# A change to a kernel

A Trainium2 kernel in raw Bass. Each change is traced through the code before it is run; then its result is given, and at the end why.

## The inputs

From the reference program:

~~~python
D_MODEL = 1024
BATCH = 1
SEQ = 256
DEPTH = 2
DEC_BATCH = 8
DEC_SEQ = 4
PAST_LEN = 2048
PAGE_SIZE = 128
SSD_HEAD_DIM = 64
SSD_INNER = D_MODEL
SSD_HEADS = SSD_INNER // SSD_HEAD_DIM
SSD_GROUPS = 2
SSD_HPG = SSD_HEADS // SSD_GROUPS
SSD_STATE = 128
SSD_CONV = 4
SSD_CHUNK = 128
SSD_CONV_DIM = SSD_INNER + 2 * SSD_GROUPS * SSD_STATE
SSD_IN = SSD_INNER + SSD_CONV_DIM + SSD_HEADS
RWKV_HEAD_DIM = 64
RWKV_DIM = D_MODEL
RWKV_HEADS = RWKV_DIM // RWKV_HEAD_DIM
RWKV_DECAY_LORA = 64
RWKV_A_LORA = 64
RWKV_GATE_LORA = 128
RWKV_IN = 3 * RWKV_DIM + RWKV_DECAY_LORA + RWKV_A_LORA + RWKV_GATE_LORA
RWKV_LN_EPS = 64e-5
MLA_HEADS = 8
MLA_NOPE = 128
MLA_ROPE = 64
MLA_QK = MLA_NOPE + MLA_ROPE
MLA_V = 128
MLA_Q_RANK = 512
MLA_KV_RANK = 256
MLA_IN = MLA_Q_RANK + MLA_KV_RANK + MLA_ROPE
MLA_OUT = MLA_HEADS * MLA_V
ROPE_BASE = 10000.0
Q_BLOCK = 128
IN_DIM = SSD_IN + RWKV_IN + MLA_IN
N_BRANCH = 3
D_FF = 2816
FFN_CONV = 3
NORM_EPS = 1e-6
~~~

The reference program's inputs, by name, type and shape:

~~~text
x_prompt: float32 [1, 256, 1024]
x_sample: float32 [8, 4, 1024]
cache_kv_latent: float32 [2, 160, 128, 256]
cache_k_rope: float32 [2, 160, 128, 64]
page_table: int32 [8, 16]
state_ssm: float32 [2, 8, 16, 64, 128]
state_ssm_conv: float32 [2, 8, 3, 1536]
state_rwkv: float32 [2, 8, 16, 64, 64]
state_rwkv_shift: float32 [2, 8, 3328]
state_ffn_conv: float32 [2, 8, 2, 5632]
norm_mix_g: float32 [2, 1024]
w_in: float32 [2, 1024, 6736]
ssd_conv_w: float32 [2, 4, 1536]
ssd_conv_b: float32 [2, 1536]
ssd_dt_bias: float32 [2, 16]
ssd_a_log: float32 [2, 16]
ssd_d: float32 [2, 16]
ssd_norm_g: float32 [2, 1024]
rwkv_shift_mu: float32 [2, 3328]
rwkv_w0: float32 [2, 1024]
rwkv_w_up: float32 [2, 64, 1024]
rwkv_a0: float32 [2, 1024]
rwkv_a_up: float32 [2, 64, 1024]
rwkv_g_up: float32 [2, 128, 1024]
rwkv_k_k: float32 [2, 1024]
rwkv_k_a: float32 [2, 1024]
rwkv_r_k: float32 [2, 16, 64]
rwkv_ln_g: float32 [2, 1024]
rwkv_ln_b: float32 [2, 1024]
mla_q_a_g: float32 [2, 512]
mla_w_q_b: float32 [2, 512, 8, 192]
mla_kv_a_g: float32 [2, 256]
mla_w_kb: float32 [2, 256, 8, 128]
mla_w_vb: float32 [2, 256, 8, 128]
mla_q_norm_g: float32 [2, 192]
mla_k_norm_g: float32 [2, 192]
w_gate: float32 [2, 1024, 3072]
b_gate: float32 [2, 3072]
w_o_ssd: float32 [2, 1024, 1024]
w_o_rwkv: float32 [2, 1024, 1024]
w_o_mla: float32 [2, 1024, 1024]
w_out: float32 [2, 1024, 1024]
norm_ffn_g: float32 [2, 1024]
ffn_w_up: float32 [2, 1024, 5632]
ffn_conv_w: float32 [2, 3, 5632]
ffn_conv_b: float32 [2, 5632]
ffn_w_down: float32 [2, 2816, 1024]
~~~

## The kernel

This version passes the check below. Parts that the changes do not touch are left out, as marked.

~~~python
from contextlib import ExitStack
import numpy as np
import concourse.bass as bass
from concourse import mybir
F32 = mybir.dt.float32
I32 = mybir.dt.int32
F32R = mybir.dt.float32r
ALU = mybir.AluOpType
ACT = mybir.ActivationFunctionType
AX = mybir.AxisListType
ds = bass.ds
P = 128
D = 1024
DT = D // P
SEQ = 256
DEPTH = 2
NB = 8
NS = 4
NSAM = NB * NS
T = SEQ + NSAM
# ... lines 21 to 28 left out
RT = RWKV_IN // P
HEADS, NOPE, ROPE, QRANK, KVRANK = 8, 128, 64, 512, 256
QK = NOPE + ROPE
D_FF = 2816
FT = D_FF // P
# ... lines 34 to 39 left out
RING = 3
BANK = 512
# ... lines 42 to 50 left out
PCOL = {}
# ... lines 52 to 66 left out
def const_array():
# ... lines 68 to 93 left out
    inv = np.float32(10000.0) ** (-np.arange(32, dtype=np.float32) / np.float32(32))
    cos, sin = np.zeros((P, 96), np.float32), np.zeros((P, 96), np.float32)
    for n, (first, rows) in enumerate(TOK):
# ... lines 97 to 111 left out
    def __init__(self, eng, sem, base=0):
        self.eng, self.sem, self.base, self.n = eng, sem, base, 0
# ... lines 114 to 120 left out
    def col(self, name, j=0, n=None, rows=P):
        at, width = CCOL[name]
        return self.const[0:rows, at + j:at + (width if n is None else j + n)]
# ... lines 124 to 126 left out
    def ldram(self, name):
        a = self.d[name]
        names = "abcdefg"[:len(a.shape) - 1]
        s = a[ds(self.layer, 1)]
        sp = " ".join(names)
        first = f"(l {names[0]})" if names else "l"
        return s.rearrange(f"l {sp} -> {first} {' '.join(names[1:])}")
class Stage:
# ... lines 135 to 143 left out
    def sem(self, name):
        s = self.nc.alloc_semaphore(name + self.tag)
        self.sems.append(s)
        return s
    def sb(self, name, shape, dt=F32):
        return self.ctx.enter_context(self.nc.sbuf_tensor(name + self.tag, shape, dt))
    def ps(self, name, shape, dt=F32):
        return self.ctx.enter_context(self.nc.psum_tensor(name + self.tag, shape, dt))
    def adopt(self, sems):
        self.sems += sems
# ... lines 154 to 171 left out
def load_x(nc, k):
    with Stage(nc) as st:
        x_tm = st.sb("x_tm", [P, 3, D])
        banks = st.ps("x_banks", [P, 8, BANK])
        loaded, transposed, copied = st.sem("x_loaded"), st.sem("x_transposed"), st.sem("x_copied")
# ... lines 177 to 204 left out
def round_unit(nc, act, ring, heads, loaded, multiplied, rounded, turn, slot, first, per=16, tiles=DT * 2):
    act.wait_ge(loaded[slot], (turn + 1) * per)
    if not first:
        act.wait_ge(multiplied, (turn - 1) * RING + (slot + 1))
    nc.scalar.copy(heads[:, slot, 0:tiles * P], ring[:, slot, 0:tiles * P]).then_inc(rounded, 1)
def rest_unit(ops, eng, ring, heads, rests, rounded, split, turn, slot, tiles=DT * 2):
    eng.wait_ge(rounded, turn * RING + (slot + 1))
    ops.tensor_tensor(rests[:, slot, 0:tiles * P], ring[:, slot, 0:tiles * P],
                            heads[:, slot, 0:tiles * P].bitcast(F32), ALU.subtract).then_inc(split, 1)
def product(nc, out, wh, wl, xh, xl, start, stop):
    nc.tensor.matmul(out, wh, xh, start=start, stop=False)
    nc.tensor.matmul(out, wh, xl, start=False, stop=False)
    return nc.tensor.matmul(out, wl, xh, start=False, stop=stop)
# ... lines 218 to 232 left out
def mla_project(nc, k):
    w = k.ldram("w_in")
    with Stage(nc) as st:
        ring, ring0 = st.sb("mla_w", [P, 3, DT, 256]), st.sb("mla_w_first_rest", [P, 6, 256])
        heads, rests = st.sb("mla_w_heads", [P, 2, DT, 256], F32R), st.sb("mla_w_rests", [P, 2, DT, 256], F32R)
        sq = st.sb("mla_sq", [P, 6, T])
        inv = k.latent_inverse
# ... lines 240 to 246 left out
        banks = st.ps("mla_banks", [P, 8, BANK])
        loaded = [st.sem(f"weights_loaded{i}") for i in range(4)]
# ... lines 249 to 253 left out
        rounded, split, kv_in = st.sem("weights_rounded"), st.sem("weights_split"), st.sem("w_kb_w_vb_loaded")
        made, kept, squared = st.sem("products_made"), st.sem("products_kept"), st.sem("squared")
        summed, inverse, scaled = st.sem("summed"), st.sem("inverse_root"), st.sem("scaled")
# ... lines 257 to 306 left out
                        last = nc.tensor.matmul(banks[:, n, 0:T], k.col("ones"), sq[:, t, :], start=t == t0, stop=t == t1 - 1)
# ... lines 308 to 400 left out
def mla_qkv(nc, k):
    with Stage(nc) as st:
# ... lines 403 to 408 left out
        sq = k.sq
        banks = st.ps("qkv_banks", [P, 8, BANK])
        loaded, step, gathered = st.sem("weights_loaded"), st.sem("dve_step"), st.sem("pages_gathered")
        k_made, v_made, q_made, q_kept, k_kept, v_kept = (st.sem(n) for n in ("k_rows_made", "v_rows_made", "q_rows_made", "q_kept", "k_kept", "v_kept"))
        gain_made, gain_kept = st.sem("gain_made"), st.sem("gain_T_kept")
        k_whole, q_rope, k_squared, q_squared, k_summed, q_summed, inverse, q_normed, k_normed = (st.sem(n) for n in (
            "k_rope_joined", "q_rotated", "k_squared", "q_squared", "k_summed", "q_summed", "inverse_root", "q_normed", "k_normed"))
# ... lines 416 to 430 left out
        with st.block() as block:
# ... lines 432 to 521 left out
            def _(act):
# ... lines 523 to 541 left out
                def norm_queries(n):
# ... lines 543 to 551 left out
                    one = ss[:, n, :, :]
# ... lines 553 to 634 left out
        banks = st.ps("attn_banks", [P, 8, BANK])
# ... lines 636 to 787 left out
def mla_absorb(nc, k):
    with Stage(nc) as st:
        kbT = st.sb("w_kb_T", [P, HEADS, KVRANK])
        sq = st.sb("new_key_sq", [NSAM, HEADS * NOPE])
# ... lines 792 to 794 left out
        banks = st.ps("absorb_banks", [P, 8, BANK])
        turned, t_kept, made, qa_kept = st.sem("kb_turned"), st.sem("kb_T_kept"), st.sem("qa_made"), st.sem("qa_kept")
        new_made, squared, summed, inverse, step = (st.sem(n) for n in ("new_keys_made", "new_squared", "new_summed", "new_inverse", "dve_step"))
        w_heads = st.sem("weight_heads_ready")
# ... lines 799 to 882 left out
def rwkv_sample_pool(nc, k, pool, step):
    c = Chain(pool, step)
    R, W, K, V, KK, KKA = range(6)
# ... lines 886 to 909 left out
def cache_attention(nc, k):
# ... lines 911 to 922 left out
    with Stage(nc) as st:
# ... lines 924 to 938 left out
        top, inv, diag = (reuse(1600 + 32 * n, 1, 32)[:, 0, :] for n in range(3))
        diag = diag[0:32, :]
        kpe_sq = k.samT[:, 0:2, :, :].rearrange("p a b c -> p (a b c)").rearrange("p (j c) -> p j c", c=ROPE)
        sq = st.sb("key_sq", [P, 2, KW + 32])
# ... lines 943 to 955 left out
        turned, headed, t_kept, keyed, scored, squared, summed, taken = (st.sem(n) for n in (
            "page_turned", "page_head_ready", "page_T_ready", "page_keys_made", "page_scored", "page_squared", "page_summed", "page_scores_kept"))
        rope_sq, rope_sum, tot, inverse = (st.sem(n) for n in ("rope_squared", "rope_summed", "sumsq_total", "inverse_root"))
        scaled, topped, top_turned, peaked, spread, shifted, exped = (st.sem(n) for n in (
# ... lines 960 to 979 left out
        with st.block() as block:
# ... lines 981 to 1024 left out
            def _(pe):
# ... lines 1026 to 1046 left out
                def finish(b, slot, at):
# ... lines 1048 to 1056 left out
                        nc.tensor.matmul(mbank[:, 288:320], k.const[0:32, CCOL["ones"][0]:CCOL["ones"][0] + P], diag[:, :],
                                         start=True, stop=True, skip_group_check=True).then_inc(spread, 1)
                    if at in VALUES:
# ... lines 1060 to 1063 left out
                        for j in range(*VALUES[at]):
                            g = j % 4
                            c = lat[:, slot, j, :] if j < PAGES else new_c1[:, :]
                            last = nc.tensor.matmul(mbank[32 * g:32 * g + 32, 0:LW], s[:, slot, j, :], c, start=j < 4, stop=j + 4 >= J,
                                                    skip_group_check=True)
# ... lines 1069 to 1216 left out
def ssd_project(nc, k):
    G, NZ, NX, NU = 2, 4, 6, 10
    ORDER = [NZ, NZ + 1, 0, NZ + 2, NZ + 3, 1, NZ + 4, NZ + 5, 2, 3, NU]
    AT = [ORDER.index(NZ + x) for x in range(NX)]
    W = 3 + SEQ + NB * (3 + NS)
    w = k.ldram("w_in")
    with Stage(nc) as st:
        ring = st.sb("w_ring", [P, RING, DT * G * P])
        heads, rests = st.sb("w_heads", [P, RING, DT * G * P], F32R), st.sb("w_rests", [P, RING, DT * G * P], F32R)
        raw = st.sb("xbc_padded", [P, RING, G, W])
# ... lines 1227 to 1232 left out
        v_ready, inverse, normed, y_out, y_back, y_turned = (st.sem(n) for n in (
            "var_ready", "inverse_root", "y_normed", "y_stored", "y_back", "y_turned"))
        banks = st.ps("ssd_banks", [P, 8, BANK])
        loaded = [st.sem(f"weights_loaded{r}") for r in range(RING)]
        piece_in = [st.sem(f"first_piece_loaded{q}") for q in range(3)]
        piece_rounded, piece_split = st.sem("first_pieces_rounded"), st.sem("first_pieces_split")
        rounded, split = st.sem("weights_rounded"), st.sem("weights_split")
        def piece(buf, q):
            return buf[:, 0, 2 * q * G * P:2 * (q + 1) * G * P]
        made, freed, step = (st.sem(n) for n in ("unit_made", "unit_evacuated", "dve_step"))
# ... lines 1243 to 1248 left out
        with st.block() as block:
# ... lines 1250 to 1270 left out
            def _(pe):
# ... lines 1272 to 1305 left out
                pe.wait_ge(split, NU + 1)
# ... lines 1307 to 1312 left out
            def _(act):
# ... lines 1314 to 1319 left out
                def heads_of(u):
                    round_unit(nc, act, ring, heads, loaded, made, rounded, u // RING, u % RING, u < RING)
# ... lines 1322 to 1324 left out
                act.wait_ge(loaded[0], 16)
                nc.scalar.copy(piece(heads, 3), piece(ring, 3)).then_inc(rounded, 1)
                act.wait_ge(v_ready, 1)
                nc.scalar.activation(stat2[:, :], stat2[:, :], ACT.Ln, bias=k.col("rwkv_eps"), scale=1.0 / 64).then_inc(inverse, 1)
                act.wait_ge(inverse, 1)
                nc.scalar.activation(stat2[:, :], stat2[:, :], ACT.Exp, scale=-0.5).then_inc(inverse, 1)
# ... lines 1331 to 1355 left out
            def _(dve):
# ... lines 1357 to 1364 left out
                for q in range(3):
                    dve.wait_ge(piece_rounded, q + 1)
                    nc.vector.tensor_tensor(piece(rests, q), piece(ring, q), piece(heads, q).bitcast(F32), ALU.subtract).then_inc(piece_split, 1)
                dve.wait_ge(rounded, 1)
                nc.vector.tensor_tensor(piece(rests, 3), piece(ring, 3), piece(heads, 3).bitcast(F32), ALU.subtract).then_inc(split, 1)
# ... lines 1370 to 1372 left out
                nc.vector.tensor_copy(k.o_mla[:, :, SEQ:T], banks[:, 6, 0:HEADS * NSAM].rearrange("p (h c) -> p h c", h=HEADS)).then_inc(v_kept, 1)
                rest_unit(nc.vector, dve, ring, heads, rests, rounded, split, 0, 1)
                def keep_last(x):
                    r, t0 = x % RING, 2 * x
                    c(nc.vector.tensor_copy(sample[:, r, :, :, 0:3], k.sconv_T[:, t0:t0 + 2, :].rearrange("p g (b j) -> p g b j", j=3)))
                    dve.wait_ge(freed, AT[x] + 1)
                    nc.vector.tensor_copy(last_T[:, t0:t0 + 2, 0:3], raw[:, r, :, SEQ:SEQ + 3]).then_inc(kept, 1)
                    nc.vector.tensor_copy(last_T[:, t0:t0 + 2, 3:27].rearrange("p g (b j) -> p g b j", j=3), sample[:, r, :, :, NS:NS + 3]).then_inc(kept, 1)
                def convolve(x):
                    r, t0 = x % RING, 2 * x
# ... lines 1383 to 1396 left out
                for x in range(NX):
                    for u in range(max(2, 2 * x + 1), min(2 * x + 3, NU + 1)):
                        rest_unit(nc.vector, dve, ring, heads, rests, rounded, split, u // RING, u % RING)
                    if x == 3:
                        dve.wait_ge(y_turned, 1)
                        for t in range(DT):
                            last = nc.vector.tensor_scalar(k.o_rwkv[:, t, SEQ:T], banks[:, 7, t * NSAM:(t + 1) * NSAM],
                                                           k.par("rwkv_ln_g", t), k.par("rwkv_ln_b", t), ALU.mult, ALU.add)
                        c(last)
                        c(nc.vector.tensor_tensor(k.o_rwkv[:, :, SEQ:T], k.o_rwkv[:, :, SEQ:T], k.sam_bonus[:, :, :], ALU.add))
                        nc.vector.tensor_tensor(k.o_rwkv[:, :, SEQ:T], k.o_rwkv[:, :, SEQ:T], k.sam_gate[:, :, :], ALU.mult)
# ... lines 1408 to 1410 left out
                        keep_last(x + 1)
                    convolve(x)
def merge(nc, k):
    N = 3 * DT
# ... lines 1415 to 1425 stand in the diff
        made, gated, joined, step = (st.sem(n) for n in ("unit_made", "gate_ready", "unit_joined", "dve_step"))
        branches = (("w_o_rwkv", k.o_rwkv, 1), ("w_o_mla", k.o_mla, 2), ("w_o_ssd", k.yT, 0))
        sq, inv = merged, gate
        squared, summed, inverse, y_ready = (st.sem(n) for n in ("squared", "squares_summed", "inverse_root", "ssd_normed"))
# ... lines 1430 to 1437 left out
        with st.block() as block:
            @block.sync
            def _(sp):
                for u in range(NU):
                    r = u % RING
                    if u >= RING:
                        sp.wait_ge(split, u - RING + 1)
                    for g in range(2):
                        if u < N:
                            br, d = u // DT, u % DT
                            src = wg[:, gate_tile(u) * P:(gate_tile(u) + 1) * P] if g == 0 else k.ldram(branches[br][0])[:, d * P:(d + 1) * P]
                        else:
                            d = 2 * (u - N) + g
                            src = k.ldram("w_out")[:, d * P:(d + 1) * P]
                        if u == 0:
                            for half in range(2):
                                q = 2 * g + half
                                sp.dma_start(piece(ring, q).rearrange("p (t n) -> p t n", n=P),
                                             src[half * HALF:(half + 1) * HALF].rearrange("(t p) n -> p t n", p=P)).then_inc(loaded[0] if g else piece_in[q], 16)
# ... lines 1457 to 1464 stand in the diff
                        last = nc.tensor.matmul(banks[:, 6 + g, 0:T], k.col("ones"), sq[:, 4 * g + t, :], start=t == 0, stop=t == 3)
                    last.then_inc(summed, 1)
                for u in range(NU):
                    r, br = u % RING, u // DT
                    if u == 3:
                        pe.wait_ge(inverse, 2)
                    if u:
                        pe.wait_ge(split, u + 1)
                    if u >= 4:
                        pe.wait_ge(joined, u - 3)
                    for g in range(2):
                        if u == 0 and g == 1:
                            pe.wait_ge(split, 1)
                        if g == 0 and u < N:
                            xh, xl = k.hh, k.hl
                        else:
                            if u % DT == 0:
                                pe.wait_ge(out_split, br + 1 if br < 3 else 3 + DT)
                            xh, xl = oh[:, br % 2, :, :], ol[:, br % 2, :, :]
                        for t in range(DT):
                            if u == 0 and g == 0 and t % 4 == 0:
                                pe.wait_ge(piece_split, t // 4 + 1)
                            c = slice((g * DT + t) * P, (g * DT + t + 1) * P)
# ... lines 1488 to 1493 stand in the diff
                    if u < NU:
                        round_unit(nc, act, ring, heads, loaded, made, rounded, u // RING, u % RING, u < RING, per=32)
                for g in range(2):
                    nc.scalar.activation(sq[:, 4 * g:4 * g + 4, :], k.yT[:, 4 * g:4 * g + 4, :], ACT.Square).then_inc(squared, 1)
# ... lines 1498 to 1500 left out
                act.wait_ge(loaded[0], 32)
                nc.scalar.copy(heads[:, 0, 2 * HALF:4 * HALF], ring[:, 0, 2 * HALF:4 * HALF]).then_inc(rounded, 1)
                nc.scalar.copy(oh[:, 0, :, :], branches[0][1][:, :, :]).then_inc(out_rounded, 1)
                heads_of(1)
                for g in range(2):
                    act.wait_ge(summed, g + 1)
                    nc.scalar.activation(inv[:, g, :], banks[:, 6 + g, 0:T], ACT.Ln, bias=k.col("eps"), scale=1.0 / 512).then_inc(inverse, 1)
                act.wait_ge(inverse, 2)
                nc.scalar.activation(inv[:, :, :], inv[:, :, :], ACT.Exp, scale=-0.5).then_inc(inverse, 1)
                for u in range(N):
# ... lines 1511 to 1516 left out
                    heads_of(u + 2)
# ... lines 1518 to 1520 left out
                    if u >= 2:
                        act.wait_ge(joined, u - 1)
                    nc.scalar.activation(gate[:, u % 2, :], banks[:, 2 * (u % 4), 0:T], ACT.Sigmoid, bias=k.par("b_gate", gate_tile(u))).then_inc(gated, 1)
                    if u >= 2 * DT + 1:
                        act.wait_ge(joined, u)
                        nc.scalar.copy(oh[:, 1, u - 1 - 2 * DT, :], merged[:, u - 1 - 2 * DT, :]).then_inc(out_rounded, 1)
                act.wait_ge(joined, N)
# ... lines 1528 to 1533 stand in the diff
                def rests_of(u):
                    if u < NU:
                        rest_unit(nc.vector, dve, ring, heads, rests, rounded, split, u // RING, u % RING)
                def merged_rest(d):
                    dve.wait_ge(out_rounded, 3 + d + 1)
                    nc.vector.tensor_tensor(ol[:, 1, d, :], merged[:, d, :], oh[:, 1, d, :].bitcast(F32), ALU.subtract).then_inc(out_split, 1)
                for q in range(2):
                    dve.wait_ge(piece_rounded, q + 1)
                    nc.vector.tensor_tensor(piece(rests, q), piece(ring, q), piece(heads, q).bitcast(F32), ALU.subtract).then_inc(piece_split, 1)
                dve.wait_ge(rounded, 1)
                nc.vector.tensor_tensor(rests[:, 0, 2 * HALF:4 * HALF], ring[:, 0, 2 * HALF:4 * HALF],
                                        heads[:, 0, 2 * HALF:4 * HALF].bitcast(F32), ALU.subtract).then_inc(split, 1)
                dve.wait_ge(out_rounded, 1)
                nc.vector.tensor_tensor(ol[:, 0, :, :], branches[0][1][:, :, :], oh[:, 0, :, :].bitcast(F32), ALU.subtract).then_inc(out_split, 1)
                rests_of(1)
# ... lines 1549 to 1552 left out
                for u in range(N):
                    d = u % DT
                    if u in SPLIT_AT:
                        br = SPLIT_AT[u]
                        dve.wait_ge(out_rounded, br + 1)
                        nc.vector.tensor_tensor(ol[:, br % 2, :, :], branches[br][1][:, :, :], oh[:, br % 2, :, :].bitcast(F32), ALU.subtract).then_inc(out_split, 1)
                    rests_of(u + 2)
# ... lines 1560 to 1563 left out
                    if u < DT:
                        nc.vector.tensor_tensor(merged[:, d, :], ps, gate[:, u % 2, :], ALU.mult).then_inc(joined, 1)
                    else:
                        c(nc.vector.tensor_tensor(term[:, :], ps, gate[:, u % 2, :], ALU.mult))
                        nc.vector.tensor_tensor(merged[:, d, :], merged[:, d, :], term[:, :], ALU.add).then_inc(joined, 1)
                        dve.wait_ge(joined, u + 1)
                for d in (DT - 2, DT - 1):
# ... lines 1571 to 1576 stand in the diff
def ffn(nc, k):
    W = 2 + SEQ + NB * (2 + NS)
# ... lines 1579 to 1605 stand in the diff
        last2 = last_T[:, :, :].rearrange("p (g t) c -> p g t c", g=2)
        state2 = k.fconv_T[:, :, :].rearrange("p (g t) c -> p g t c", g=2)
        def down(u):
            return ((0, 0), (1, 0), (0, 1), (1, 1))[u - FT] if u < FT + 4 else ((u - FT) // 2, (u - FT) % 2)
        with st.block() as block:
# ... lines 1611 to 1632 stand in the diff
                        pe.wait_ge(freed, (i - 1) * RING + r + 1)
                    for g in range(2):
                        for t in range(DT):
# ... lines 1636 to 1642 stand in the diff
                for u in range(FT, FT + ND):
                    r, (d, half) = u % RING, down(u)
                    if d == 0:
                        pe.wait_ge(act_split, FT if half else HT)
                    pe.wait_ge(split, u + 1)
                    if d >= 2 and half == 0:
# ... lines 1649 to 1655 stand in the diff
                        q = u - FT - 1
                        pe.wait_ge(freed, FT)
                        if q >= 6:
                            pe.wait_ge(rows_kept, q - 5)
                        for i in range(4):
# ... lines 1661 to 1663 left out
            def _(act):
                def silu(u, r):
                    act.wait_ge(convolved, u + 1)
                    nc.scalar.activation(gate[:, r, 0:W - 2], acc[:, r, 0, 0:W - 2], ACT.Silu).then_inc(silu_done, 1)
                def round_product(u, r):
# ... lines 1669 to 1678 stand in the diff
                    u = i * RING + r
                    if isinstance(i, int) and u + 2 >= FT:
                        heads_of(*ahead(i, r), tiles=HT)
                    else:
                        heads_of(*ahead(i, r))
# ... lines 1684 to 1687 left out
                    nc.scalar.copy(raw[:, r, :, 2:2 + SEQ], src[:, :, 0:SEQ])
# ... lines 1689 to 1699 left out
                for u in range(FT, FT + ND):
                    if u + 2 < FT + ND:
                        heads_of((u + 2) // RING, (u + 2) % RING, False, tiles=HT)
                    q = u - FT - 1
                    if 0 <= q < 11:
# ... lines 1705 to 1709 left out
                        c = slice(q * BANK, (q + 1) * BANK)
                        act.dma_start(k.ldram("p_ffn_conv").rearrange("o j c -> (o j) c")[:, c], rows[0:2, q % 3, :]).then_inc(stored[q % 3], 16)
                        act.dma_start(k.ldram("s_ffn_conv").rearrange("b j c -> (b j) c")[:, c], rows[2:2 + 2 * NB, q % 3, :]).then_inc(stored[q % 3], 16)
                for r in range(3):
                    act.wait_ge(stored[r], 32 * len(range(r, 11, 3)))
            @block.vector
            def _(dve):
# ... lines 1717 to 1731 stand in the diff
                rests_of(0, 1)
                PER = 3
                def product_rest(u, r):
                    dve.wait_ge(act_rounded, u + 1)
                    one = (slice(None), ds(u, 1), slice(None))
                    nc.vector.tensor_tensor(al[one].rearrange("p o t -> p (o t)"), prod[:, r, :],
                                            ah[one].bitcast(F32).rearrange("p o t -> p (o t)"), ALU.subtract).then_inc(act_split, 1)
                def finish(u, r):
                    dve.wait_ge(silu_done, u + 1)
                    nc.vector.tensor_tensor(prod[:, r, 0:SEQ], gate[:, r, 0:SEQ], acc[:, r, 1, 0:SEQ], ALU.mult)
                    nc.vector.tensor_tensor(prod[:, r, SEQ:T].rearrange("p (b s) -> p b s", s=NS), gate_s[:, r, :, 0:NS],
                                            acc_s[:, r, 1, :, 0:NS], ALU.mult).then_inc(unit_done, 1)
                def unit(i, r, first):
                    u = i * RING + r
                    if isinstance(i, int) and u + 2 >= FT:
                        rests_of(*ahead(i, r)[0:2], tiles=HT)
# ... lines 1748 to 1756 left out
                    for j in range(3):
                        for g in range(2):
                            at = PCOL["ffn_conv_w01"][0] + j * 2 * FT if j < 2 else PCOL["ffn_conv_w2"][0]
                            tap = k.params[:, ds(u + (at + g * FT), 1)]
                            bias = k.params[:, ds(u + (PCOL["ffn_conv_b"][0] + g * FT), 1)]
# ... lines 1762 to 1776 left out
                dve.wait_ge(act_split, FT - 3)
# ... lines 1778 to 1780 left out
                for u in range(FT, FT + ND):
# ... lines 1782 to 1784 left out
                    if half:
                        dve.wait_ge(made, u + 1)
                        nc.vector.tensor_tensor(k.xT[:, d, :], banks[:, 6 + d % 2, 0:T], k.xT[:, d, :], ALU.add).then_inc(added, 1)
# ... lines 1788 to 1790 left out
        banks = st.ps("x_banks", [P, 6, BANK])
# ... lines 1792 to 1810 left out
def norm_squares(nc, src, sq, squared):
    for d in range(DT):
        nc.scalar.activation(sq[:, d, :], src[:, d, :], ACT.Square).then_inc(squared, 1)
def norm_sum(nc, k, pe, total, sq, squared, summed):
    for d in range(DT):
        pe.wait_ge(squared, d + 1)
        last = nc.tensor.matmul(total, k.col("ones"), sq[:, d, :], start=d == 0, stop=d == DT - 1, skip_group_check=True)
    last.then_inc(summed, 1)
def norm_inverse(nc, k, act, total, inv, summed, inverse):
    act.wait_ge(summed, 1)
    nc.scalar.activation(inv, total, ACT.Ln, bias=k.col("eps"), scale=1.0 / D).then_inc(inverse, 1)
    act.wait_ge(inverse, 1)
    nc.scalar.activation(inv, inv, ACT.Exp, scale=-0.5).then_inc(inverse, 1)
def norm_scale(nc, k, dve, src, gain, sq, inv, inverse, scaled):
    dve.wait_ge(inverse, 2)
    for d in range(DT):
        nc.vector.scalar_tensor_tensor(sq[:, d, :], src[:, d, :], k.par(gain, d), inv, ALU.mult, ALU.mult).then_inc(scaled, 1)
def norm_heads(nc, act, sq, heads, scaled, headed):
    for d in range(DT):
        act.wait_ge(scaled, d + 1)
        nc.scalar.copy(heads[:, d, :], sq[:, d, :]).then_inc(headed, 1)
def norm_rests(nc, dve, sq, heads, rests, headed, rested):
    for d in range(DT):
        dve.wait_ge(headed, d + 1)
        nc.vector.tensor_tensor(rests[:, d, :], sq[:, d, :], heads[:, d, :].bitcast(F32), ALU.subtract).then_inc(rested, 1)
def rwkv_enter(nc, k):
    UNITS = [24, 25] + list(range(8, 16)) + list(range(0, 8)) + list(range(16, 24))
    N = len(UNITS)
# ... lines 1839 to 1848 left out
    KK = {10: 0, 12: 1, 16: 2, 19: 3}
# ... lines 1850 to 1857 left out
    with Stage(nc) as st:
        ring = st.sb("w_ring", [P, RING, DT * P])
        heads, rests = st.sb("w_heads", [P, RING, DT * P], F32R), st.sb("w_rests", [P, RING, DT * P], F32R)
# ... lines 1861 to 1866 left out
        inv = squares[:, 1, :]
        last_T = st.sb("last_u", [P, RT, 1 + NB])
        keep_mu, keep_ka = st.sb("one_minus_mu", [P, RT]), st.sb("one_minus_k_a", [P, DT])
        sq = k.o_rwkv
# ... lines 1871 to 1875 left out
        banks = st.ps("u_banks", [P, 8, BANK])
        total, turn_shift = banks[:, 6, 0:T], banks[:, 6, T:T + RT * NB]
        loaded = [st.sem(f"weights_loaded{r}") for r in range(RING)]
        rounded, split = st.sem("weights_rounded"), st.sem("weights_split")
# ... lines 1880 to 1884 left out
        squared, summed, inverse, scaled, headed, rested = (st.sem(n) for n in (
# ... lines 1886 to 1891 left out
        cum_ready, before, to_end, e_before, e_end, samples_kept = (st.sem(n) for n in (
            "decay_sums_ready", "sum_before_ready", "sum_to_end_ready", "exp_before", "exp_to_end", "kk_samples_kept"))
# ... lines 1894 to 1917 left out
        def two(buf, p, cols=slice(None)):
            return buf[:, 2 * p:2 * p + 2, cols]
        prompt = slice(0, SEQ)
        with st.block() as block:
# ... lines 1922 to 2052 left out
            def _(act):
# ... lines 2054 to 2101 left out
                def k_factor(p):
                    if p >= 2:
                        act.wait_ge(bonus_sum, 2 * p - 2)
                    for i in range(2):
                        d = 2 * p + i
                        last = nc.scalar.activation(pairs[:, p % 2, i, :], k.aT[:, d, :], ACT.Identity,
                                                    bias=keep_ka[:, d:d + 1], scale=k.par("rwkv_k_a", d))
# ... lines 2109 to 2290 left out
def rwkv_tiles(nc, k):
    CHUNKS = SEQ // CH
    with Stage(nc) as st:
        def flat(buf):
            return buf.rearrange("p a b -> p (a b)")[:, 0:CHUNKS * BANK].rearrange("p (c n) -> p c n", n=BANK)
        L, Ln, X, Y, Z, BR, KR, v_tm = (st.sb(n, [P, CHUNKS, BANK]) for n in ("L", "L_level", "X", "Y", "Z", "BR", "KR", "v_tm"))
# ... lines 2297 to 2300 left out
        TA, TK, G, R = X, Z, L, Ln
# ... lines 2302 to 2304 left out
        banks = st.ps("tile_banks", [P, 8, BANK])
        made = {n: st.sem(f"{n}_made") for n in ("v", "l", "ka", "br", "kav", "kr", "alpha", "x", "z", "y_inv", "bend", "ta", "tk",
                                                 "kend", "g", "r", "h", "s", "y", "y_state", "st")}
# ... lines 2308 to 2340 left out
        def tiles(buf, g):
# ... lines 2342 to 2583 left out
                copied = gather_pages(sp, k, GATHER["tiles"], gathered)
# ... lines 2585 to 2588 left out
def ssd_tiles(nc, k):
    SAM = 2
    cols = [slice(first, first + rows) for first, rows in TOK]
    with Stage(nc) as st:
# ... lines 2593 to 2604 left out
        banks = st.ps("ssd_banks", [P, 8, BANK])
# ... lines 2606 to 2626 left out
        with st.block() as block:
            @block.tensor
            def _(pe):
                ident = k.col("ident")
                def one(out, lhs, rhs):
# ... lines 2632 to 2856 left out
            def _(dve):
# ... lines 2858 to 2869 left out
                def scaled(n, slot, made, first):
# ... lines 2871 to 2960 left out
                sp.wait_ge(p_kept, 1)
                sp.dma_start(k.ldram("p_ssm").rearrange("o (t h) p n -> (o h p) t n", h=2), xdd[:, 0, :].rearrange("p (t n) -> p t n", n=P)).then_inc(p_out, 16)
                sp.wait_ge(s_out, 16 * NB)
                sp.wait_ge(p_out, 16)
def layer_program(nc, k):
    def sb_in(scope, side="left"):
        return lambda name, shape: scope.enter_context(nc.sbuf_tensor(name, shape, F32, side=side))
    with ExitStack() as lay:
        rw = ExitStack()
        k.fT = sb_in(rw)("fT", [P, RT, T])
        sb = sb_in(lay, "right")
        k.o_rwkv = sb("o_rwkv", [P, DT, T])
        k.y_rows = k.o_rwkv[:, :, :].rearrange("p a b -> p (a b)")[:, 0:2 * D].rearrange("p (n d) -> p n d", n=2)
        k.sam_bonus, k.sam_gate = sb("sam_bonus", [P, DT, NSAM]), sb("sam_gate", [P, DT, NSAM])
        k.samT = sb("samT", [P, 6, DT, NSAM])
        gates, cache = ExitStack(), ExitStack()
        with rw:
            sb = sb_in(gates, "right")
            k.gT, k.bonusT = sb("gT", [P, DT, SEQ]), sb("bonusT", [P, DT, SEQ])
            sb = sb_in(rw)
            k.decays = sb("decay_operands", [P, 3, DT, SEQ])
            k.alphaT, k.betaT, k.kendT = (k.decays[:, n, :, :] for n in range(3))
            k.aT = sb("aT_then_bendT", [P, DT, T])
            k.bendT = k.aT
            k.chunk_decay = sb("chunk_decay", [P, DT, SEQ // CH])
            k.first_in, k.state_stored = nc.alloc_semaphore("first_mla_weights_loaded"), nc.alloc_semaphore("prompt_state_stored")
# ... lines 2987 to 2994 stand in the diff
            k.ckvT, k.kpe_rT = sb("ckvT", [P, 2, T]), sb("kpe_rT", [ROPE, T])
            k.kpe_tm, k.new_c = sb("kpe_tm", [P, 3, ROPE]), sb("new_c", [P, KVRANK])
            k.w_kb, k.qr = sb("w_kb", [P, 2, HEADS * NOPE]), sb("qr", [P, 2, NB, 32])
            k.w_vb = under_y[:, 0:2 * HEADS * NOPE].rearrange("p (r e) -> p r e", r=2)
            k.new_scores = under_y[:, 2 * HEADS * NOPE:DT * T].rearrange("p (b c) -> p b c", b=NB)
            with ExitStack() as m1:
                sb = sb_in(m1)
                k.qnT, k.qrT = sb("qnT", [P, HEADS, T]), sb("qrT", [ROPE, HEADS, T])
                with ExitStack() as m2:
                    sb = sb_in(m2)
# ... lines 3005 to 3007 left out
                    gates.close()
                    k.sq, k.gain_T = sb("qk_sq", [P, 2, HEADS, QK]), sb("qk_gain_T", [P, 2])
# ... lines 3010 to 3017 left out
                    k.rows_back = nc.alloc_semaphore("rwkv_rows_back")
# ... lines 3019 to 3021 left out
                k.wh, k.wl = (cache.enter_context(nc.sbuf_tensor(n, [P, 2, WQ], F32R, side="right")) for n in ("w_kb_head", "w_kb_rest"))
                k.in_b = [nc.alloc_semaphore(f"blocks_loaded{i}") for i in range(BLK)]
                k.in_rb = [nc.alloc_semaphore(f"rope_blocks_loaded{h}") for h in range(2)]
                k.in_r = nc.alloc_semaphore("rope_keys_loaded")
                k.q_headed, k.q_split = nc.alloc_semaphore("query_heads_ready"), nc.alloc_semaphore("query_split")
                mla_absorb(nc, k)
            cache_attention(nc, k)
        cache.close()
        with ExitStack() as sd:
            sb = sb_in(sd)
# ... lines 3032 to 3037 stand in the diff
    k = Kit(nc, dram)
    k.vec_rows = dram["scratch_vec"].rearrange("r n c -> (r n c)").rearrange("(n h r d) -> n h r d", n=6, h=16, d=64)
    for name, shape in (("page_latents", (NB, 32, PAGES, 4 * KVRANK)), ("page_ropes", (NB, 32, PAGES // 2, 4, 2, ROPE))):
        dram[name] = nc.dram_tensor(name, shape, F32, kind="Internal").ap()
    k.y_by_head = dram["scratch_y"].rearrange("r c -> (r c)").rearrange("(h r d) -> h r d", h=16, d=64)
    with ExitStack() as ctx:
        def sb(name, shape, dt=F32):
            return ctx.enter_context(nc.sbuf_tensor(name, shape, dt))
        k.const = sb("const", [P, NCONST])
        k.params = sb("params", [P, 4 * P])
        k.xT = sb("xT", [P, DT, T])
        k.hh, k.hl = sb("h_heads_T", [P, DT, T], F32R), sb("h_rests_T", [P, DT, T], F32R)
        k.shift_T = sb("shift_T", [P, RT, NB])
        k.sconv_T = sb("sconv_T", [P, CT, 3 * NB])
# ... lines 3052 to 3096 left out
~~~

## The check

Each version is built for the chip and then run in the instruction-level simulator with its race detector on. The run must end, and the outputs must be finite and agree with the reference within bounds. A version can fail by a data race, a semaphore race, a deadlock, NaN or inf, wrong values, a read of memory that it has not written, or a refusal by the build. The simulator fills memory that was never written with NaN and refuses most reads of bytes that still belong to an earlier tile.

## Change 1, to the kernel above

~~~diff
--- before.py
+++ after.py
@@ -1415,11 +1415,15 @@
     NU = N + DT // 2
     wg = k.ldram("w_gate")
     with Stage(nc) as st:
+        merged = st.sb("merged", [P, DT, T])
         ring = st.sb("w_ring", [P, RING, 2 * DT * P])
         heads, rests = st.sb("w_heads", [P, RING, 2 * DT * P], F32R), st.sb("w_rests", [P, RING, 2 * DT * P], F32R)
         oh, ol = st.sb("out_heads", [P, 2, DT, T], F32R), st.sb("out_rests", [P, 2, DT, T], F32R)
         gate, term = st.sb("gate", [P, 2, T]), st.sb("gated", [P, T])
-        merged = st.sb("merged", [P, DT, T])
+        x_sq = ring[:, 1:3, :].rearrange("p r n -> p (r n)")[:, 0:DT * T].rearrange("p (d t) -> p d t", d=DT)
+        up_ring, up_heads = k.branch_pair[:, 0:2 * DT * P], k.branch_pair[:, 2 * DT * P:4 * DT * P].bitcast(F32R)
+        up_rests = merged[:, :, :].rearrange("p d t -> p (d t)")[:, 0:2 * DT * P].bitcast(F32R)
+        x_squared, x_summed, x_logged = (st.sem(n) for n in ("x_squared", "x_squares_summed", "x_logarithm"))
         banks = st.ps("merge_banks", [P, 8, BANK])
         loaded = [st.sem(f"weights_loaded{r}") for r in range(RING)]
         rounded, split, out_rounded, out_split = (st.sem(n) for n in ("weights_rounded", "weights_split", "outputs_rounded", "outputs_split"))
@@ -1457,8 +1461,17 @@
                             continue
                         sp.dma_start(ring[:, r, g * DT * P:(g + 1) * DT * P].rearrange("p (t n) -> p t n", n=P),
                                      src.rearrange("(t p) n -> p t n", p=P)).then_inc(loaded[r], 16)
+                sp.wait_ge(out_split, 3)
+                for g in range(2):
+                    sp.dma_start(up_ring[:, g * DT * P:(g + 1) * DT * P].rearrange("p (t n) -> p t n", n=P),
+                                 k.ldram("ffn_w_up")[:, g * D_FF:g * D_FF + P].rearrange("(t p) n -> p t n", p=P)).then_inc(k.up_loaded[0], 16)
             @block.tensor
             def _(pe):
+                def sum_squares(j):
+                    pe.wait_ge(x_squared, j + 1)
+                    for d in (2 * j, 2 * j + 1):
+                        last = nc.tensor.matmul(banks[:, 0, 0:T], k.col("ones"), x_sq[:, d, :], start=d == 0, stop=d == DT - 1, skip_group_check=True)
+                    return last
                 for g in range(2):
                     pe.wait_ge(squared, g + 1)
                     for t in range(4):
@@ -1488,6 +1501,11 @@
                             last = product(nc, banks[:, 2 * (u % 4) + g, 0:T], heads[:, r, c], rests[:, r, c],
                                            xh[:, t, :], xl[:, t, :], t == 0, t == DT - 1)
                     last.then_inc(made, 1)
+                    if u == NU - 2:
+                        sum_squares(0)
+                        sum_squares(1)
+                sum_squares(2)
+                sum_squares(3).then_inc(x_summed, 1)
             @block.scalar
             def _(act):
                 def heads_of(u):
@@ -1528,6 +1546,19 @@
                 nc.scalar.copy(oh[:, 1, DT - 1, :], merged[:, DT - 1, :]).then_inc(out_rounded, 1)
                 for u in range(N + 2, NU):
                     heads_of(u)
+                nc.scalar.activation(k.x_inverse[:, 0:1], k.col("ones")[:, 0:1], ACT.Ln)
+                def square_pair(j):
+                    act.wait_ge(joined, N + j + 1)
+                    nc.scalar.activation(x_sq[:, 2 * j:2 * j + 2, :], k.xT[:, 2 * j:2 * j + 2, :], ACT.Square).then_inc(x_squared, 1)
+                square_pair(0)
+                act.wait_ge(k.up_loaded[0], 32)
+                nc.scalar.copy(up_heads, up_ring).then_inc(k.up_rounded, 1)
+                for j in range(1, 4):
+                    square_pair(j)
+                act.wait_ge(x_summed, 1)
+                nc.scalar.activation(k.x_inverse, banks[:, 0, 0:T], ACT.Ln, bias=k.col("eps"), scale=1.0 / D).then_inc(x_logged, 1)
+                act.wait_ge(x_logged, 1)
+                nc.scalar.activation(k.x_inverse, k.x_inverse, ACT.Exp, scale=-0.5)
             @block.vector
             def _(dve):
                 c = Chain(dve, step)
@@ -1571,6 +1602,9 @@
                     merged_rest(d)
                 for u in range(N, NU):
                     rests_of(u + 2)
+                    if u == NU - 2:
+                        dve.wait_ge(k.up_rounded, 1)
+                        nc.vector.tensor_tensor(up_rests, up_ring, up_heads.bitcast(F32), ALU.subtract).then_inc(k.up_split, 1)
                     dve.wait_ge(made, u + 1)
                     d = 2 * (u - N)
                     nc.vector.tensor_tensor(k.xT[:, d:d + 2, :], banks[:, 2 * (u % 4):2 * (u % 4) + 2, 0:T], k.xT[:, d:d + 2, :], ALU.add).then_inc(joined, 1)
@@ -1579,27 +1613,31 @@
     HT, ND = FT // 2, 2 * DT
     wu = k.ldram("ffn_w_up")
     with Stage(nc) as st:
-        ring = st.sb("w_ring", [P, RING, 2 * DT * P])
-        heads, rests = st.sb("w_heads", [P, RING, 2 * DT * P], F32R), st.sb("w_rests", [P, RING, 2 * DT * P], F32R)
-        raw = st.sb("up_padded", [P, RING, 2, W])
+        UNIT = 2 * DT * P
+        first_w, first_h = st.sb("w_first", [P, UNIT]), st.sb("w_first_heads", [P, UNIT], F32R)
+        prod = st.sb("ffn_product", [P, RING, T])
+        beside = st.sb("beside_first_weights", [P, 2 * DT * T + 2 * NB * 32 - 2 * UNIT - RING * T])
+        first_r = st.sb("w_first_rests", [P, UNIT], F32R)
+        ring12, heads12, rests12 = st.sb("w_ring", [P, 2, UNIT]), st.sb("w_heads", [P, 2, UNIT], F32R), st.sb("w_rests", [P, 2, UNIT], F32R)
+        ring, heads, rests = ([one[:, :], two[:, 0, :], two[:, 1, :]] for one, two in ((first_w, ring12), (first_h, heads12), (first_r, rests12)))
         work = st.sb("squares_then_conv", [P, RING * 3 * W])
         sq = work[:, 0:DT * T].rearrange("p (d t) -> p d t", d=DT)
         acc = work[:, 0:RING * 2 * W].rearrange("p (r g w) -> p r g w", r=RING, g=2)
         gate = work[:, RING * 2 * W:RING * 3 * W].rearrange("p (r w) -> p r w", r=RING)
-        prod = st.sb("ffn_product", [P, RING, T])
+        raw = st.sb("up_padded", [P, RING, 2, W])
         ah, al = st.sb("ffn_act_heads", [P, FT, T], F32R), st.sb("ffn_act_rests", [P, FT, T], F32R)
         last_T = st.sb("conv_last", [P, 2 * FT, 2 + 2 * NB])
         rows = st.sb("conv_last_rows", [2 + 2 * NB, 3, BANK])
         banks = st.ps("ffn_banks", [P, 8, BANK])
-        loaded = [st.sem(f"weights_loaded{r}") for r in range(RING)]
-        rounded, split, act_rounded, act_split = (st.sem(n) for n in ("weights_rounded", "weights_split", "product_rounded", "product_split"))
+        loaded, rounded, split = k.up_loaded, k.up_rounded, k.up_split
+        st.adopt(loaded + [rounded, split])
+        act_rounded, act_split = st.sem("product_rounded"), st.sem("product_split")
         made, freed, convolved, silu_done, unit_done = (st.sem(n) for n in ("unit_made", "unit_evacuated", "unit_convolved", "silu_ready", "unit_done"))
         step, kept, turned, rows_kept = (st.sem(n) for n in ("dve_step", "pads_zero", "rows_turned", "rows_kept"))
         stored = [st.sem(f"rows_stored{r}") for r in range(3)]
         added = st.sem("x_added")
-        squared, summed, inverse, scaled, headed, rested = (st.sem(n) for n in (
-            "squared", "squares_summed", "inverse_root_ready", "norm_scaled", "norm_headed", "norm_rested"))
-        total, inv = banks[:, 7, 0:T], prod[:, 0, :]
+        scaled, headed, rested = (st.sem(n) for n in ("norm_scaled", "norm_headed", "norm_rested"))
+        inv = k.x_inverse
         sample = raw[:, :, :, 2 + SEQ:W].rearrange("p r g (b s) -> p r g b s", s=2 + NS)
         gate_s = gate[:, :, 2 + SEQ:W].rearrange("p r (b s) -> p r b s", s=2 + NS)
         acc_s = acc[:, :, :, 2 + SEQ:W].rearrange("p r g (b s) -> p r g b s", s=2 + NS)
@@ -1611,22 +1649,23 @@
             @block.sync
             def _(sp):
                 def unit(i, r, first):
+                    if first and r == 0:
+                        return
                     if not first:
                         sp.wait_ge(split, (i - 1) * RING + r + 1)
                     for g in range(2):
-                        sp.dma_start(ring[:, r, g * DT * P:(g + 1) * DT * P].rearrange("p (t n) -> p t n", n=P),
+                        sp.dma_start(ring[r][:, g * DT * P:(g + 1) * DT * P].rearrange("p (t n) -> p t n", n=P),
                                      wu[:, ds((i * RING + r) * P + g * D_FF, P)].rearrange("(t p) n -> p t n", p=P)).then_inc(loaded[r], 16)
                 rounds(FT, RING, unit)
                 for u in range(FT, FT + ND):
                     r, (d, half) = u % RING, down(u)
                     sp.wait_ge(split, u - RING + 1)
                     for q, (t0, t1) in enumerate(((0, 6), (6, HT))):
-                        sp.dma_start(ring[:, r, t0 * P:t1 * P].rearrange("p (t n) -> p t n", n=P),
+                        sp.dma_start(ring[r][:, t0 * P:t1 * P].rearrange("p (t n) -> p t n", n=P),
                                      k.ldram("ffn_w_down")[(half * HT + t0) * P:(half * HT + t1) * P, d * P:(d + 1) * P].rearrange(
                                          "(t p) n -> p t n", p=P)).then_inc(loaded[r], 16)
             @block.tensor
             def _(pe):
-                norm_sum(nc, k, pe, total, sq, squared, summed)
                 def unit(i, r, first):
                     pe.wait_ge(split, i * RING + (r + 1))
                     if not first:
@@ -1636,7 +1675,7 @@
                             if first and r == 0 and g == 0:
                                 pe.wait_ge(rested, t + 1)
                             c = slice((g * DT + t) * P, (g * DT + t + 1) * P)
-                            last = product(nc, banks[:, 2 * r + g, 0:T], heads[:, r, c], rests[:, r, c],
+                            last = product(nc, banks[:, 2 * r + g, 0:T], heads[r][:, c], rests[r][:, c],
                                            k.hh[:, t, :], k.hl[:, t, :], t == 0, t == DT - 1)
                     last.then_inc(made, 1)
                 rounds(FT, RING, unit)
@@ -1649,7 +1688,7 @@
                         pe.wait_ge(added, d - 1)
                     for t in range(HT):
                         c = slice(t * P, (t + 1) * P)
-                        last = product(nc, banks[:, 6 + d % 2, 0:T], heads[:, r, c], rests[:, r, c], ah[:, half * HT + t, :],
+                        last = product(nc, banks[:, 6 + d % 2, 0:T], heads[r][:, c], rests[r][:, c], ah[:, half * HT + t, :],
                                        al[:, half * HT + t, :], half == 0 and t == 0, half == 1 and t == HT - 1)
                     last.then_inc(made, 1)
                     if 1 <= u - FT < 12:
@@ -1669,10 +1708,10 @@
                     act.wait_ge(unit_done, u + 1)
                     nc.scalar.copy(ah[:, ds(u, 1), :].rearrange("p o t -> p (o t)"), prod[:, r, :]).then_inc(act_rounded, 1)
                 def heads_of(i, r, first, tiles=2 * DT):
-                    round_unit(nc, act, ring, heads, loaded, made, rounded, i, r, first, per=32, tiles=tiles)
-                norm_squares(nc, k.xT, sq, squared)
-                norm_inverse(nc, k, act, total, inv, summed, inverse)
-                heads_of(0, 0, True)
+                    act.wait_ge(loaded[r], (i + 1) * 32)
+                    if not first:
+                        act.wait_ge(made, (i - 1) * RING + r + 1)
+                    nc.scalar.copy(heads[r][:, 0:tiles * P], ring[r][:, 0:tiles * P]).then_inc(rounded, 1)
                 norm_heads(nc, act, sq, k.hh, scaled, headed)
                 heads_of(0, 1, True)
                 def unit(i, r, first):
@@ -1717,15 +1756,14 @@
                 nc.vector.memset(raw[:, :, :, 0:2], 0.0).then_inc(kept, 1)
                 dve.wait_ge(kept, 1)
                 def rests_of(i, r, tiles=2 * DT):
-                    rest_unit(nc.vector, dve, ring, heads, rests, rounded, split, i, r, tiles=tiles)
+                    dve.wait_ge(rounded, i * RING + r + 1)
+                    n = slice(0, tiles * P)
+                    nc.vector.tensor_tensor(rests[r][:, n], ring[r][:, n], heads[r][:, n].bitcast(F32), ALU.subtract).then_inc(split, 1)
                 def norm_rest(d):
                     dve.wait_ge(headed, d + 1)
                     nc.vector.tensor_tensor(k.hl[:, d, :], sq[:, d, :], k.hh[:, d, :].bitcast(F32), ALU.subtract).then_inc(rested, 1)
-                dve.wait_ge(inverse, 2)
                 for d in range(DT):
                     nc.vector.scalar_tensor_tensor(sq[:, d, :], k.xT[:, d, :], k.par("norm_ffn_g", d), inv, ALU.mult, ALU.mult).then_inc(scaled, 1)
-                    if d == 1:
-                        rests_of(0, 0)
                     if d >= 1:
                         norm_rest(d - 1)
                 norm_rest(DT - 1)
@@ -2987,8 +3025,9 @@
             rwkv_enter(nc, k)
             k.first_w, k.state_rows = sb_in(gates, "right")("mla_w_first", [P, 2, 256]), sb_in(gates, "right")("prompt_state_rows", [P, DT, 64])
             rwkv_tiles(nc, k)
-        k.o_mla = sb_in(lay)("o_mla", [P, HEADS, T])
-        k.yT, k.qa = sb_in(lay)("ssd_yT", [P, DT, T]), sb_in(lay)("qa", [P, 2, NB, 32])
+        k.branch_pair = sb_in(lay)("o_mla_and_ssd_yT", [P, 2 * DT * T])
+        k.o_mla, k.yT = (k.branch_pair[:, n * DT * T:(n + 1) * DT * T].rearrange("p (d t) -> p d t", d=DT) for n in range(2))
+        k.qa = sb_in(lay)("qa", [P, 2, NB, 32])
         under_y = k.yT[:, :, :].rearrange("p a b -> p (a b)")
         with ExitStack() as ml:
             sb = sb_in(ml)
@@ -3032,6 +3071,9 @@
             k.zT, k.xbcT, k.dtT = sb("silu_zT", [P, DT, T]), sb("xbcT", [P, CT, T]), sb("dtT", [SSD_HEADS, T])
             ssd_project(nc, k)
             ssd_tiles(nc, k)
+        k.up_loaded = [nc.alloc_semaphore(f"up_weights_loaded{r}") for r in range(RING)]
+        k.up_rounded, k.up_split = nc.alloc_semaphore("up_weights_rounded"), nc.alloc_semaphore("up_weights_split")
+        k.x_inverse = k.sconv_T[:, :, :].rearrange("p a b -> p (a b)")
         merge(nc, k)
     ffn(nc, k)
 def hybrid_trunk(nc, dram):
~~~

### Trace

1. The hunks, in order.
 - merge allocations: `merged` moves to the front of the stage. New views are `x_sq` (ring slots 1 and 2), `up_ring` and `up_heads` (on `k.branch_pair`) and `up_rests` (on `merged`). Three new semaphores are added.
 - merge sync: waits `out_split` 3, then two DMAs into `up_ring`, +16 each on `k.up_loaded[0]`.
 - merge tensor: `sum_squares` into bank 0 after unit 26 and after unit 27.
 - merge scalar: a one-column Ln, four square pairs, the copy to `up_heads`, then Ln and Exp on `k.x_inverse`.
 - merge vector: `up_rests` at u == NU - 2.
 - ffn: ring, heads and rests become lists over split tensors; `prod` and `raw` move; three semaphores are adopted; the square sum, the inverse and unit 0's load, head and rest go.
 - layer_program: `o_mla` and `yT` become halves of one tensor; semaphores and `x_inverse` (on `sconv_T`) are created.

2. Do the ffn names cover the bytes that merge wrote? Call the left address after `rw` closes B, in floats. `branch_pair` is 2·8·288 = 4608, so B to B+4608; `qa` is 2·8·32 = 512, up to B+5120. `sd` has closed, so `merged` starts at B+5120. After `lay` closes, ffn starts at B: `first_w` 0..2048, `first_h` 2048..4096, `prod` 864 up to 4960, `beside` 4608+512-4096-864 = 160 up to 5120, `first_r` 5120..7168. `up_ring` is 0..2048, `up_heads` 2048..4096, and `up_rests` is `merged` 0..2048 of 2304. All three coincide. `beside` is never accessed. Each size is a multiple of 128 bytes (3456, 640, 8192, 2048, 18432), so padding at that grain shifts nothing. The PE reads `first_h` and `first_r` under names that have no writer yet in ffn, but the bytes are written as F32R. Whether the builder follows F32R producers by tensor name is not printed, and the Trainium skill does not say.

3. Can the up load overwrite `o_mla` or `yT` early? The branches are 0 `o_rwkv`, 1 `o_mla`, 2 `yT`. DVE increments `out_split` once per branch after reading it, having waited on ACT's `out_rounded`; `merged_rest` comes only afterwards. So 3 means all three were read by both engines. The PE reads `oh` and `ol`. ACT's write of `up_heads`, which covers `o_mla`'s tail and 1792 columns of `yT`, follows `up_loaded[0]` 32, which follows `out_split` 3. Closed by `sp.wait_ge(out_split, 3)`.

4. Does `up_rests` overwrite live `merged`? DVE writes it at u = 26, after every `merged_rest`, whose completion it knows from `made` 25 (the PE waited `out_split` 3 + DT before unit 24), and each of those waited for ACT's copy of that tile. The squares that once sat in `merged` were consumed by the PE before `summed`. `up_ring` and `up_heads` are ready by `dve.wait_ge(k.up_rounded, 1)`, which ACT reaches through `up_loaded[0]`. Closed.

5. Does `x_sq` collide with weights? NU = 28. Units 25, 26 and 27 use slots 1, 2 and 0. Pair j writes columns 576j to 576j+576; pair 3 covers 1728..2304, so 256 columns lie in slot 2. Pair 0 waits `joined` 25. DVE's order puts `rests_of(25)` at u = 23 and `rests_of(26)` at u = 24 before joined 25. The Trainium skill says that VectorE's queue is strict FIFO. ACT rounded both slots earlier on its own queue, and DVE's rests waited on that. No later DMA targets slots 1 or 2. Pair j reads `k.xT` tiles 2j and 2j+1, which unit 24+j finishes with joined 25+j. No overlap remains.

6. Bank 0: unit u uses banks 2·(u%4) and the next, so 24 has 0 and 1, 25 has 2 and 3, 26 has 4 and 5, 27 has 6 and 7. The first sum matmul waits `x_squared` 1, which follows joined 25, DVE's read of bank 0. The last sigmoid on bank 0 was u = 20. The group stays open over unit 27, but that unit's starts clear banks 6 and 7 only; the PSUM page of the Trainium skill limits the cleared region to the output's own bank. ACT's Ln reads bank 0 after `x_summed`. No conflict.

7. Can the new waits form a cycle? ACT issues heads 26 and 27; 27 needs made 25 and a load that needs split 25. DVE u = 24 does rest 26 and joins 25. ACT squares pair 0, waits for the up load (SP has only earlier splits and `out_split` 3 ahead of it), and copies. DVE u = 25 does rest 27, needs made 26, and joins 26. ACT squares pair 1. The PE, after made 27, needs `x_squared` 2: available without unit 27. DVE u = 26 needs `up_rounded`, which ACT issued before pair 1, then made 27, and joins 27. The PE runs unit 27 with split 28, already given at u = 25. DVE joins 28, ACT squares pair 3, `x_summed` fires. It ends.

8. `x_inverse`: CT = 1536/128 = 12 and 12·24 = 288 = T, so shapes agree. Its last printed reader, `keep_last`, is in ssd_project. The one-column Ln reads ones and writes 0; the full Ln comes after the `x_summed` round trip, and Exp waits `x_logged`. Exp carries no increment, and DVE in ffn reads it without a wait, so the order rests on the end of the stage. Those lines of Stage are left out, as is the place where `sconv_T` is next filled. The printed `k.xT` join of merge is likewise read by ffn with no wait on `joined`.

9. ffn counts. Entering, `loaded[0]` = 32, `rounded` = 1, `split` = 1. Sync skips first r = 0. `heads_of(0, 1)` brings rounded to 2, and `rests_of(0, 1)` waits 2. The PE's unit 0 waits split 1, already there. Slot 0 at i = 1: the load waits split 1, loaded becomes 64, ACT waits (1+1)·32 = 64 and made 1. A middle unit, i = 3, r = 1, waits split 8, loaded 128, made 8, matching the old formulas. The last unit, u = 37 (turn 12, slot 1), waits loaded 416. `st.adopt(loaded + [rounded, split])` puts the five among the stage's semaphores, as the old ones were, for the second layer.

10. Removed blocks: `inverse`, `squared` and `summed` go with every waiter printed. `sq` is now first written by DVE's scaling, and `norm_heads` waits `scaled`. `prod` no longer holds `inv`. Bank 7 loses only `total`. New operands are SBUF for ACT and DVE, with one PSUM read on ACT; starts are 4-byte aligned. ffn grows by 640 bytes; merge keeps its tensors.

11. The riskiest new access is the PE's read of `first_h` and `first_r`, written in merge under other names. The byte sums of step 2 and the adopted `split` of 1 close it as far as printed lines go. The remaining doubt is a builder or simulator rule on names, and the unseen stage end. The forecast is that it passes.

Verdict before the run: it passes the check (chance of passing: 76 in 100).

### Result

The version read memory that it had not written, or went out of bounds.

~~~text
RuntimeError: Attempt to read data for sbuf tensor w_first_heads_12 (id: 151) accessed memory that's potentially conflicting with
  - o_mla_and_ssd_yT (line 3005, 
~~~

## Why change 1 failed

Another version passed the same check. Against the failing version (the hunks that bear on the fault; 5 others are left out):

~~~diff
--- before.py
+++ after.py
@@ -1421,8 +1421,7 @@
         oh, ol = st.sb("out_heads", [P, 2, DT, T], F32R), st.sb("out_rests", [P, 2, DT, T], F32R)
         gate, term = st.sb("gate", [P, 2, T]), st.sb("gated", [P, T])
         x_sq = ring[:, 1:3, :].rearrange("p r n -> p (r n)")[:, 0:DT * T].rearrange("p (d t) -> p d t", d=DT)
-        up_ring, up_heads = k.branch_pair[:, 0:2 * DT * P], k.branch_pair[:, 2 * DT * P:4 * DT * P].bitcast(F32R)
-        up_rests = merged[:, :, :].rearrange("p d t -> p (d t)")[:, 0:2 * DT * P].bitcast(F32R)
+        up_ring, up_heads, up_rests = first_up_unit(k)
         x_squared, x_summed, x_logged = (st.sem(n) for n in ("x_squared", "x_squares_summed", "x_logarithm"))
         banks = st.ps("merge_banks", [P, 8, BANK])
         loaded = [st.sem(f"weights_loaded{r}") for r in range(RING)]
@@ -1608,23 +1607,23 @@
                     dve.wait_ge(made, u + 1)
                     d = 2 * (u - N)
                     nc.vector.tensor_tensor(k.xT[:, d:d + 2, :], banks[:, 2 * (u % 4):2 * (u % 4) + 2, 0:T], k.xT[:, d:d + 2, :], ALU.add).then_inc(joined, 1)
+def first_up_unit(k):
+    return [a[:, :, :].rearrange("p d t -> p (d t)")[:, 0:2 * DT * P] for a in (k.o_rwkv, k.hh, k.hl)]
 def ffn(nc, k):
     W = 2 + SEQ + NB * (2 + NS)
     HT, ND = FT // 2, 2 * DT
     wu = k.ldram("ffn_w_up")
     with Stage(nc) as st:
         UNIT = 2 * DT * P
-        first_w, first_h = st.sb("w_first", [P, UNIT]), st.sb("w_first_heads", [P, UNIT], F32R)
-        prod = st.sb("ffn_product", [P, RING, T])
-        beside = st.sb("beside_first_weights", [P, 2 * DT * T + 2 * NB * 32 - 2 * UNIT - RING * T])
-        first_r = st.sb("w_first_rests", [P, UNIT], F32R)
         ring12, heads12, rests12 = st.sb("w_ring", [P, 2, UNIT]), st.sb("w_heads", [P, 2, UNIT], F32R), st.sb("w_rests", [P, 2, UNIT], F32R)
-        ring, heads, rests = ([one[:, :], two[:, 0, :], two[:, 1, :]] for one, two in ((first_w, ring12), (first_h, heads12), (first_r, rests12)))
+        ring, heads, rests = ([one, two[:, 0, :], two[:, 1, :]] for one, two in zip(first_up_unit(k), (ring12, heads12, rests12)))
+        nh, nl = st.sb("normed_heads_T", [P, DT, T], F32R), st.sb("normed_rests_T", [P, DT, T], F32R)
         work = st.sb("squares_then_conv", [P, RING * 3 * W])
         sq = work[:, 0:DT * T].rearrange("p (d t) -> p d t", d=DT)
         acc = work[:, 0:RING * 2 * W].rearrange("p (r g w) -> p r g w", r=RING, g=2)
         gate = work[:, RING * 2 * W:RING * 3 * W].rearrange("p (r w) -> p r w", r=RING)
         raw = st.sb("up_padded", [P, RING, 2, W])
+        prod = st.sb("ffn_product", [P, RING, T])
         ah, al = st.sb("ffn_act_heads", [P, FT, T], F32R), st.sb("ffn_act_rests", [P, FT, T], F32R)
         last_T = st.sb("conv_last", [P, 2 * FT, 2 + 2 * NB])
         rows = st.sb("conv_last_rows", [2 + 2 * NB, 3, BANK])
@@ -3003,11 +3002,11 @@
 def layer_program(nc, k):
     def sb_in(scope, side="left"):
         return lambda name, shape: scope.enter_context(nc.sbuf_tensor(name, shape, F32, side=side))
-    with ExitStack() as lay:
+    with ExitStack() as layer, ExitStack() as lay:
         rw = ExitStack()
         k.fT = sb_in(rw)("fT", [P, RT, T])
+        k.o_rwkv = sb_in(layer, "right")("o_rwkv", [P, DT, T])
         sb = sb_in(lay, "right")
-        k.o_rwkv = sb("o_rwkv", [P, DT, T])
         k.y_rows = k.o_rwkv[:, :, :].rearrange("p a b -> p (a b)")[:, 0:2 * D].rearrange("p (n d) -> p n d", n=2)
         k.sam_bonus, k.sam_gate = sb("sam_bonus", [P, DT, NSAM]), sb("sam_gate", [P, DT, NSAM])
         k.samT = sb("samT", [P, 6, DT, NSAM])
@@ -3075,7 +3073,8 @@
         k.up_rounded, k.up_split = nc.alloc_semaphore("up_weights_rounded"), nc.alloc_semaphore("up_weights_split")
         k.x_inverse = k.sconv_T[:, :, :].rearrange("p a b -> p (a b)")
         merge(nc, k)
-    ffn(nc, k)
+        lay.close()
+        ffn(nc, k)
 def hybrid_trunk(nc, dram):
     k = Kit(nc, dram)
     k.vec_rows = dram["scratch_vec"].rearrange("r n c -> (r n c)").rearrange("(n h r d) -> n h r d", n=6, h=16, d=64)
~~~

The checker ties bytes to the tensor that wrote them; the check's text states this: the simulator "refuses most reads of bytes that still belong to an earlier tile". In merge, ACT's `nc.scalar.copy(up_heads, up_ring)` writes through `k.branch_pair`, allocated as `o_mla_and_ssd_yT`. ffn then allocates `first_h` as `w_first_heads`, and nothing in ffn writes it before PE unit 0 reads `heads[r][:, c]` with r = 0. Per partition that read covers floats 2048 to 4096 of the region, inside the 4608 of `branch_pair`: exactly the pair in the message. `first_r` over `merged` is the same kind of read, likely refused next; not run.

The repair makes `first_up_unit(k)` return views of `k.o_rwkv`, `k.hh` and `k.hl`, called in both merge and ffn, so writer and reader share one tensor. `k.o_rwkv` moves to the `layer` scope and `lay.close()` precedes `ffn(nc, k)`, so it stays allocated; `nh, nl` take over the normed activations. This cures the aliasing by removing the dependence on matching addresses.

On a chip, if allocation is stack-like as step 2 takes it, the addresses coincide (`first_h` at 2048, `first_r` at 5120) and the bytes would be right. There only the checker objects; not run on a chip.

The trace in hindsight. Step 2 went wrong, and step 11 rested on it. Step 2 found the exact read: the PE reads `first_h` and `first_r` "under names that have no writer yet in ffn". It then narrowed the matter to "Whether the builder follows F32R producers by tensor name is not printed" and let equal addresses stand as the close. The assumption was that correct bytes suffice. The printed check says otherwise: most reads of bytes that still belong to an earlier tile are refused.

Three printed facts decided it: `k.branch_pair` is the write's tensor, `first_h` is a fresh `st.sb("w_first_heads", ...)`, and sync returns at `if first and r == 0` while `heads_of(0, 0, True)` is gone, so no write under the new name precedes the matmul. Step 11's claim that the byte sums "close it" is false for the same reason; equal sums show the overlap the checker objects to. The recounted sums of steps 2, 5, 6, 7 and 9 hold. Step 1's "three semaphores are adopted" is a miscount that did not bear on the fault: `loaded + [rounded, split]` is five semaphores under three names, as step 9 counts.

To carry over. When a change prefetches data in one stage and reads it in the next through a newly allocated tensor at the same address, check that the writes and first reads go through the same live allocation; under this checker equal addresses are not enough.
